# A change to a kernel

A Trainium2 kernel in Tile. Each change is traced through the code before it is run; then its result is given, and at the end why.

## The inputs

From the reference program:

~~~python
D_MODEL = 1024
BATCH = 1
SEQ = 256
DEPTH = 2
CHUNK = 64
N_A_LAYERS = DEPTH // 2
N_B_LAYERS = DEPTH - N_A_LAYERS
A_HEADS = 8
A_KEY_DIM = 128
A_VAL_DIM = D_MODEL // A_HEADS
A_FORGET_DIM = A_HEADS * A_KEY_DIM
A_IN_DIM = 2 * A_FORGET_DIM + 2 * D_MODEL
B_HEADS = 16
B_HEAD_DIM = D_MODEL // B_HEADS
B_DIM = B_HEADS * B_HEAD_DIM
B_PAST_CHUNKS = 8
B_BAND = (B_PAST_CHUNKS + 1) * CHUNK
REL_CLIP = 256
N_REL = REL_CLIP + CHUNK
FFN_DIM = -(-8 * D_MODEL // (3 * 256)) * 256
NORM_EPS = 1e-6
N_MOD = 6
MASK_VALUE = -1e30
MIN_FORGET = 1e-30
DEPTH_2 = 1
N_MIXERS = 4
N_HEADS = 16
GROUP_HEADS = N_HEADS // N_MIXERS
HEAD_DIM = D_MODEL // N_HEADS
GROUP_WIDTH = GROUP_HEADS * HEAD_DIM
MOBA_BLOCK = 256
MOBA_TOPK = 3
NSA_KV_HEADS = 1
NSA_CMP_LEN = 32
NSA_CMP_STRIDE = 16
NSA_CMP_HIDDEN = 2 * HEAD_DIM
NSA_SEL_BLOCK = 64
NSA_SEL_TOPN = 16
NSA_WINDOW = 512
DIFF_QK_DIM = HEAD_DIM // 2
SWA_KV_HEADS = 2
SWA_WINDOW = 128
D_FF = 4 * D_MODEL
CONV_WIDTH = 3
Q_BLOCK = 128
def setup_inputs(seed=0):
    out = dict(first_inputs(seed))
    for name, value in second_inputs(seed + 1).items():
        if name != "x":
            out[name + "_2"] = value
    return out
def setup_inputs(seed=0):
    import zlib
    import numpy as np
    out = dict(_drawn_inputs(seed))
    spreads = {}
    factors = {'norm_mix': 6.692,
     'norm_ffn': 4.598,
     'a_out_norm': 8.0,
     'kv_norm': 8.0,
     'kv_mod_b': 3.176,
     'attn_post_norm_2': 3.529,
     'ffn_pre_norm_2': 3.439,
     'ffn_post_norm_2': 52.672,
     'nsa_cmp_pos_k_2': 54.129,
     'nsa_cmp_b1_k_2': 200.0,
     'nsa_cmp_b1_v_2': 50.388,
     'diff_lambda_q1_2': 6.335,
     'diff_lambda_k1_2': 3.244,
     'diff_lambda_q2_2': 6.954,
     'diff_lambda_k2_2': 4.731,
     'diff_subln_2': 4.637,
     'swa_sinks_2': 117.296,
     'ffn_conv_b_2': 24.36,
     'nsa_cmp_w1_k_2': 3.253,
     'nsa_cmp_w2_k_2': 3.364,
     'nsa_cmp_pos_v_2': 6.331}
    for name, (base, spread) in spreads.items():
        noise = np.random.default_rng([zlib.crc32(name.encode()), seed]).standard_normal(out[name].shape)
        drawn = base * np.exp(spread * noise) if base else spread * noise
        out[name] = jnp.asarray(drawn.astype(out[name].dtype))
    for name, factor in factors.items():
        out[name] = (out[name] * factor).astype(out[name].dtype)
    return out
~~~

## The kernel

This version passes the check below. Parts that the changes do not touch are left out, as marked.

~~~python
import math
from contextlib import ExitStack
import numpy as np
import concourse.bass as bass
import concourse.tile as tile
from concourse import mybir
from concourse._compat import with_exitstack
F32 = mybir.dt.float32
F32R = mybir.dt.float32r
I32 = mybir.dt.int32
AF = mybir.ActivationFunctionType
OP = mybir.AluOpType
AX = mybir.AxisListType
P = 128
D = 1024
KT = 8
# ... lines 17 to 22 left out
RAW_BUFS = 7
WT_BUFS = 3
AHEAD = 2
UNIT = 1088
DEV = None
# ... lines 28 to 73 left out
    def __init__(self, k, w, pieces, raw=False):
        self.k, self.w, self.pieces, self.raw_only = k, w, pieces, raw
        self.raw = self.hi = self.lo = None
class Step:
    def __init__(self, fn, units=(), cost=1.0):
        self.fn, self.units, self.cost, self.before = fn, list(units), cost, None
def weave(main, side, start=0.0, end=1.0):
    if not side:
        return list(main)
    total = sum(s.cost for s in main)
    side_total = sum(s.cost for s in side)
    out, done, j, sdone = [], 0.0, 0, 0.0
    for m in main:
        while j < len(side) and done >= total * (start + (end - start) * sdone / side_total):
            out.append(side[j])
            sdone += side[j].cost
            j += 1
        out.append(m)
        done += m.cost
    out.extend(side[j:])
    return out
@with_exitstack
def kernel_body(ctx: ExitStack, tc: tile.TileContext, x, c, mod_w, mod_b, norm_mix, norm_ffn,
# ... lines 97 to 105 left out
    PE, DV, SC, GP, SY = nc.tensor, nc.vector, nc.scalar, nc.gpsimd, nc.sync
    PE, DV, SC, GP, SY = [DEV.wrap(e) if DEV else e for e in (PE, DV, SC, GP, SY)]
    cst = ctx.enter_context(tc.tile_pool(name="cst", bufs=1))
    big = ctx.enter_context(tc.tile_pool(name="big", bufs=1))
    wts = ctx.enter_context(tc.tile_pool(name="wts", bufs=1))
    wk = ctx.enter_context(tc.tile_pool(name="wk", bufs=2))
    phase = {}
    ps = ctx.enter_context(tc.tile_pool(name="ps", bufs=1, space=bass.MemoryType.PSUM))
    ctx.enter_context(tc.manual_schedule())
    def slot(i, dt=F32, w=2048):
        return big.tile([P, w], dt, name=f"s{i}", tag=f"s{i}", bufs=1)
    def bank(tag="b", bufs=3):
        return ps.tile([P, 512], F32, name="pb_" + tag, tag=tag, bufs=bufs)
# ... lines 119 to 125 left out
    def ph(w, name, bufs=2, dt=F32, tag=None):
        return phase["p"].tile([P, w], dt, name=name, tag=tag or name, bufs=bufs)
    def small(w, name, bufs=2, dt=F32):
        return wk.tile([P, w], dt, name=name, tag=name, bufs=bufs)
# ... lines 130 to 134 left out
    def emit_dma(u):
        u.raw = wts.tile([P, UNIT], F32, name="w_raw", tag="w_raw", bufs=RAW_BUFS)[:, :u.k * u.w]
        u.raw = u.raw.rearrange("p (k w) -> p k w", k=u.k)
# ... lines 138 to 140 left out
    def emit_conv(u):
# ... lines 142 to 144 left out
        raw = u.raw.rearrange("p k w -> p (k w)")
# ... lines 146 to 171 left out
    def run(steps):
        for st in steps:
# ... lines 174 to 176 left out
        for st in steps:
            pump()
            for u in st.units:
# ... lines 180 to 182 left out
            DEV and DEV.step(st)
            if st.before:
                st.before()
            st.fn(*st.units)
            for i, u in enumerate(st.units):
                if u.raw_only:
                    consumed[pos - len(st.units) + i] = True
                else:
                    state["used_w"] += 1
    def unit_A(w, r0, c0, k=4, width=256):
        ap = w[r0:r0 + k * P, c0:c0 + width].rearrange("(k p) m -> p k m", p=P)
        return Unit(k, width, [(0, width, ap)])
    def unit_row(w, r0):
        ap = w[r0:r0 + P, :].rearrange("(k p) m -> p k m", p=P)
        return Unit(1, D, [(0, D, ap)])
    def unit_gemv(w, r0, c0):
        ap = w[r0:r0 + P, c0:c0 + D].rearrange("(k p) m -> p k m", p=P)
        return Unit(1, D, [(0, D, ap)], raw=True)
    def mm3(o, whi, wlo, xhi, xlo, start, stop):
        PE.matmul(o, lhsT=whi, rhs=xhi, start=start, stop=False, skip_group_check=True)
        PE.matmul(o, lhsT=whi, rhs=xlo, start=False, stop=False, skip_group_check=True)
        PE.matmul(o, lhsT=wlo, rhs=xhi, start=False, stop=stop, skip_group_check=True)
    def lin_A(w, c0, act, evac):
        box = {}
        def half(i, u):
            if i == 0:
                box["p"] = bank()
            p = box["p"]
# ... lines 211 to 217 left out
        return [Step(lambda u: half(0, u), [unit_A(w, 0, c0)], 2.6),
                Step(lambda u: half(1, u), [unit_A(w, 512, c0)], 2.6)]
    def lin_B(w, c0, act, evac):
        box = {}
        def quarter(i, u):
            if i == 0:
                box["p"] = [acc_bank(), acc_bank()]
            xhi, xlo = act()
            for b in range(2):
                for k in range(2):
                    mm3(box["p"][b], xhi[:, 2 * i + k, P * b:P * b + P], xlo[:, 2 * i + k, P * b:P * b + P],
                        u.hi[:, k], u.lo[:, k], i == 0 and k == 0, i == 3 and k == 1)
            if i == 3:
                evac(box["p"])
        return [Step(lambda u, i=i: quarter(i, u), [unit_A(w, 256 * i, c0, 2, 512)], 2.6) for i in range(4)]
    def acc_pairs(acc, u, k_hi, k_lo, js, start, stop):
        for j in js:
            for m in (2 * j, 2 * j + 1):
                mm3(acc[j][:, 256 * (m % 2):256 * (m % 2) + 256], u.hi[:, 0, P * m:P * m + P],
                    u.lo[:, 0, P * m:P * m + P], k_hi, k_lo, start and m % 2 == 0, stop)
    def out_proj(w, ks, operand, evac):
        box = {}
        def first(i, u):
            if i == 0:
                box["a"] = [acc_bank() for _ in range(4)]
            hi, lo = operand(ks[i])
            acc_pairs(box["a"], u, hi, lo, range(4), i == 0, False)
        def last(ua, ub):
            n = len(ks)
            for j in range(4):
                for i, u in ((n - 2, ua), (n - 1, ub)):
                    hi, lo = operand(ks[i])
                    acc_pairs(box["a"], u, hi, lo, [j], False, i == n - 1)
                evac(j, box["a"][j])
        st = [Step(lambda u, i=i: first(i, u), [unit_row(w, P * ks[i])], 2.6) for i in range(len(ks) - 2)]
        st.append(Step(last, [unit_row(w, P * ks[-2]), unit_row(w, P * ks[-1])], 5.2))
        return st
    early = cst.tile([P, 256], F32, name="early")
    ident, mean_d = early[:, 0:128], early[:, 128:256]
    crow = cst.tile([KT, P], F32, name="crow")
    va = cst.tile([P, P], F32, name="va")
    vb = cst.tile([P, P], F32, name="vb")
    vc = cst.tile([P, P], F32, name="vc")
    va_t = cst.tile([P, P], F32, name="va_t")
    vb_t = cst.tile([P, P], F32, name="vb_t")
    vc_t = cst.tile([P, P], F32, name="vc_t")
# ... lines 264 to 269 stand in the diff
    pos_r = cst.tile([32, P], F32, name="pos_r")
    pos_t = cst.tile([P, 32], F32, name="pos_t")
    lam_v = cst.tile([P, 128], F32, name="lam_v")
    lam_s = cst.tile([P, 4], F32, name="lam_s")
    sinks_b = cst.tile([P, 4], F32, name="sinks_b")
    sinks_8 = cst.tile([P, 4], F32, name="sinks_8")
    neg_lam = lam_s[:, 2:3]
    def rows(ap):
        n = 1
        for d in ap.shape:
            n *= d
# ... lines 281 to 289 left out
    vb_list = [("kv_norm", kv_norm), ("kv_mod_b", kv_mod_b), ("a_lb", a_lb), ("a_out_norm", a_out_norm),
# ... lines 291 to 298 left out
    def vcol(n):
        o, r, _ = VB[n]
        return vb_t[:, o:o + r]
    modb = [va_t[:, 0:48], va_t[:, 48:96]]
    nmix = [va_t[:, 96:104], va_t[:, 104:112]]
    nffn = [va_t[:, 112:120], va_t[:, 120:128]]
    hbox = {}
    def hT():
        return hbox["h"]
    x_tok = [slot(5 + i)[:, :D] for i in range(2)]
    def load_early():
        SC.dma_start(crow, rows(c))
        SC.dma_start(early, t_early)
        for b in range(2):
            SC.dma_start(x_tok[b], x[0, P * b:P * b + P, :])
        SC.dma_start(va[0:96], rows(mod_b))
# ... lines 315 to 320 stand in the diff
        GP.dma_start(vc[0:96], rows(ffn_conv_w_2))
        for i in range(2):
            GP.dma_start(vb[vb_rows:vb_rows + 1, 64 * i:64 * i + 64], diff_subln_2)
        for i, w in enumerate((nsa_cmp_w2_k_2, nsa_cmp_w2_k_2, nsa_cmp_w2_v_2)):
            GP.dma_start(w2c[:, 64 * i:64 * i + 64], w[0])
        GP.dma_start(pos_r[:, 0:64], nsa_cmp_pos_k_2[0])
        GP.dma_start(pos_r[:, 64:128], nsa_cmp_pos_v_2[0])
        for i, w in enumerate((diff_lambda_q1_2, diff_lambda_q2_2, diff_lambda_k1_2, diff_lambda_k2_2)):
            GP.dma_start(lam_v[:, 32 * i:32 * i + 32], bass.AP(tensor=w.tensor, offset=w.offset, ap=[[0, P], [1, 32]]))
        GP.dma_start(sinks_b, bass.AP(tensor=swa_sinks_2.tensor, offset=swa_sinks_2.offset, ap=[[0, P], [1, 4]]))
# ... lines 331 to 337 stand in the diff
    def square(src, w=512):
        sq = small(512, "sq", 3)
        SC.activation(sq[:, :w], src, AF.Square)
        return sq
    def x_prep(j):
        if j == 0:
            hbox["h"] = slot(0).rearrange("p (k t) -> p k t", k=KT)
            st0["st"] = bank()
        p = acc_bank()
        for m in range(2):
            for b in range(2):
                PE.transpose(p[:, 256 * m + P * b:256 * m + P * b + P],
# ... lines 350 to 352 left out
        if j:
            stat_mm(st0["st"], st0["sq"], j - 1)
        st0["sq"] = sq
        if j == 3:
            stat_mm(st0["st"], sq, 3)
            st0["r"] = rstd_of(st0["st"][:, 0:256])
    def stat_mm(st, sq, j, n=4):
        for m in range(2):
            PE.matmul(st[:, 0:256], lhsT=mean_d, rhs=sq[:, 256 * m:256 * m + 256], start=j == 0 and m == 0,
                      stop=j == n - 1 and m == 1)
    def rstd_of(st, w=256, name="rstd", bufs=2):
        r = small(512, name, bufs)[:, :w]
        SC.activation(r, st, AF.Ln, bias=epsc, scale=1.0)
        SC.activation(r, r, AF.Exp, scale=-0.5)
        return r
    def vec_prep():
        p = bank()
        PE.transpose(p[:, 0:P], va, ident)
        DV.tensor_copy(va_t, p[:, 0:P])
    def vec_prep2():
        p = bank()
        n = vb_rows + 1
        PE.transpose(p[:, 0:n], vb[0:n], ident[0:n, 0:n])
        PE.transpose(p[:, P:P + 96], vc[0:96], ident[0:96, 0:96])
        PE.transpose(p[:, 256:288], pos_r, ident[0:32, 0:32])
# ... lines 378 to 381 left out
        DV.tensor_scalar(cols[:, 72:73], vb_t[:, vb_rows:vb_rows + 1], 1.0 - lam0, None, op0=OP.mult)
        DV.tensor_mul(lam_v[:, 0:64], lam_v[:, 0:64], lam_v[:, 64:128])
        DV.tensor_reduce(lam_s[:, 0:2], lam_v[:, 0:64].rearrange("p (i d) -> p i d", i=2), axis=AX.X, op=OP.add)
        SC.activation(lam_s[:, 0:2], lam_s[:, 0:2], AF.Exp)
        DV.tensor_sub(neg_lam, lam_s[:, 1:2], lam_s[:, 0:1])
        DV.tensor_scalar(sinks_8, sinks_b, 8.0, None, op0=OP.mult)
        DV.tensor_scalar(neg_lam, neg_lam, -lam0, None, op0=OP.add)
    def gemv(w, c0, dst, bias):
        box = {}
        def acc(k, u):
            if k == 0:
                box["g"] = bank("gv", 1)
            g = box["g"]
            for j in range(4):
                PE.matmul(g[32 * j:32 * j + 32, 0:256], lhsT=crep[:, k, :], rhs=u.raw[:, 0, 256 * j:256 * j + 256],
                          start=k == 0, stop=k == KT - 1, tile_position=(0, 32 * j))
            if k == KT - 1:
                box["s"] = small(256, "gsb", 2)
                SC.copy(box["s"], g[:, 0:256])
        def fin():
            p = bank()
            for i in range(2):
                PE.transpose(p[:, P * i:P * i + P], box["s"][:, P * i:P * i + P], ident)
            src = p[:, 0:256].rearrange("p (i j r) -> p j i r", i=2, j=4)[:, :, :, 0]
# ... lines 406 to 412 stand in the diff
    def a_col(dst, gain, sc):
        DV.scalar_tensor_tensor(dst, sc, 1.0, gain, op0=OP.add, op1=OP.mult)
    ubox = {}
    def apply(tag, slots, A, B, rstd):
        hi = slot(slots[0], F32R).rearrange("p (k t) -> p k t", k=KT)
        lo = slot(slots[1], F32R).rearrange("p (k t) -> p k t", k=KT)
        ubox[tag] = (hi, lo)
        ts = []
        for k in range(KT + 1):
            if k < KT:
                t = small(256, "nt", 3)
                ts.append(t)
                DV.scalar_tensor_tensor(t, hT()[:, k], A[:, k:k + 1], rstd, op0=OP.mult, op1=OP.mult)
                if B is None:
                    SC.copy(hi[:, k], t)
                else:
                    SC.activation(hi[:, k], t, AF.Identity, bias=B[:, k:k + 1], scale=1.0)
            if k:
                if B is None:
                    DV.tensor_sub(lo[:, k - 1], ts[k - 1], hi[:, k - 1].bitcast(F32))
                else:
                    DV.scalar_tensor_tensor(lo[:, k - 1], ts[k - 1], B[:, k - 1:k], hi[:, k - 1].bitcast(F32),
                                            op0=OP.add, op1=OP.subtract)
# ... lines 436 to 444 stand in the diff
                k = 2 * j + m
                DV.scalar_tensor_tensor(hT()[:, k], p[:, 256 * m:256 * m + 256], gate()[:, k:k + 1], hT()[:, k],
                                        op0=OP.mult, op1=OP.add)
            sq = square(hT()[:, 2 * j:2 * j + 2].rearrange("p k t -> p (k t)"))
            if j == 0:
                stat["p"] = bank()
                if tables:
                    exp_tables()
            stat[j] = sq
            stat_lag(j, [stat])
        return evac
    steps = []
    st0 = {}
# ... lines 458 to 460 left out
    def start_t():
        a_col(cols[:, 0:8], nmix[0], mod(0, 1))
        load_vectors()
    prep = [Step(vec_prep)] + [Step(lambda j=j: x_prep(j), [], 1.5) for j in range(4)]
    steps.append(Step(start_c))
    steps += weave(gemv_mod(0, 1) + [Step(start_t)] + gemv_mod(0, 0), prep, 0.2, 0.65)
    tab = {}
    LATE = 3 * P + 2 * 384 + 120 + 30 + 15
    late = cst.tile([P, LATE], F32, name="late")
# ... lines 470 to 473 left out
    one_lb, lb = cols[:, 8:16], cols[:, 16:24]
    def start_u():
        apply("u0", (1, 2), cols[:, 0:8], mod(0, 0), st0["r"])
        vec_prep2()
        open_phase("hg")
        tab["m"] = ph(12 * P, "mtab", 1, F32R)
        tab["p"] = ph(6 * 32, "pairm", 1, I32)
        GP.dma_start(tab["p"], t_pair)
        tab["raw"] = ph(4096, "x", 2)[:, 0:12 * P]
        GP.dma_start(tab["raw"], t_span)
        GP.dma_start(late, t_late)
        a = vcol("a_lb")
        z = small(KT, "lbz", 1)
        DV.tensor_sub(z, a, a)
        SC.activation(z, z, AF.Exp)
        r = small(KT, "lbr", 1)
# ... lines 490 to 492 left out
        DV.tensor_scalar(one_lb, lb, -1.0, 1.0, op0=OP.mult, op1=OP.add)
        DV.tensor_scalar(cols[:, 24:32], one_lb, -1.0, None, op0=OP.mult)
    steps.append(Step(start_u))
    T = {}
    wa = a_w_in[0]
    def start_hgrn():
        T["q"] = slot(3).rearrange("p (k t) -> p k t", k=KT)
        T["sg"] = slot(5).rearrange("p (k t) -> p k t", k=KT)
        T["k"] = slot(4).rearrange("p (k t) -> p k t", k=KT)
        T["f"] = slot(7).rearrange("p (k t) -> p k t", k=KT)
        v = slot(6)
        T["v"] = [v[:, 0:D], v[:, D:2 * D]]
    steps.append(Step(start_hgrn))
    for j in range(4):
        def ev_q(p, j=j):
            SC.activation(T["q"][:, 2 * j:2 * j + 2].rearrange("p k t -> p (k t)"), p, AF.Silu)
        steps += lin_A(wa, 256 * j, act("u0"), ev_q)
    for j in range(4):
        def ev_g(p, j=j):
            SC.activation(T["sg"][:, 2 * j:2 * j + 2].rearrange("p k t -> p (k t)"), p, AF.Silu)
        steps += lin_A(wa, 3072 + 256 * j, act("u0"), ev_g)
    for j in range(4):
        def ev_f(p, j=j):
            sg = small(512, "sig", 2)
            SC.activation(sg, p, AF.Sigmoid)
            for m in range(2):
                h = 2 * j + m
                s_ = sg[:, 256 * m:256 * m + 256]
                DV.tensor_scalar(T["f"][:, h], s_, one_lb[:, h:h + 1], lb[:, h:h + 1], op0=OP.mult, op1=OP.add)
                DV.tensor_scalar(T["k"][:, h], s_, cols[:, 24 + h:25 + h], one_lb[:, h:h + 1], op0=OP.mult,
                                 op1=OP.add)
        steps += lin_A(wa, 1024 + 256 * j, act("u0"), ev_f)
# ... lines 525 to 554 left out
    def hg_e(p, h, i):
# ... lines 556 to 558 left out
        for s in range(2):
            b = bank()
            c0 = 512 * s + (1024 if i == 1 and s == 0 else 0)
# ... lines 562 to 579 left out
    def hg_s(p, ls):
        b = acc_bank() if p < 3 else bank()
        if ls == (0,):
# ... lines 583 to 590 left out
            for h in range(2):
                PE.matmul(b[:, P * h:P * h + P], lhsT=X[p][:, h, 0, 0, :], rhs=X[p][:, h, 0, 1, :], start=True,
# ... lines 593 to 596 left out
        if ls == (1,):
            for a in range(4):
                g = X[p][:, a // 2, 1, a % 2, :]
                PE.matmul(b[0:64, 64 * a:64 * a + 64], lhsT=g[:, 0:64], rhs=g[:, 64:P], start=True, stop=True)
            SC.copy(ab[0:64, :, 64:P], b[0:64, 0:256].rearrange("p (a t) -> p a t", a=4))
            return
        if ls == (2,):
            for a in range(4):
                g = X[p][:, a // 2, 2, a % 2, :]
                for j in (0, 64):
                    PE.matmul(b[j:j + 32, 32 * a:32 * a + 32], lhsT=g[:, j:j + 32], rhs=g[:, j + 32:j + 64],
# ... lines 608 to 611 left out
        for i, l in enumerate(ls):
            for a in range(4):
# ... lines 614 to 618 left out
                for j in range(0, P, 32):
                    PE.matmul(b[j:j + 32, P * i + 32 * a:P * i + 32 * a + 32], lhsT=gl[:, j:j + 32],
# ... lines 621 to 629 left out
    def hg_pv(p):
        b = acc_bank() if p < 2 else bank("gv", 1)
        OP_[p] = b
        for h in range(2):
            vs = [T["v"][i][:, P * (2 * p + h):P * (2 * p + h) + P] for i in range(2)]
            PE.matmul(b[:, 256 * h:256 * h + P], lhsT=vs[0], rhs=AB[p][:, 256 * h:256 * h + P], start=True, stop=True)
            PE.matmul(b[:, 256 * h + P:256 * h + 256], lhsT=vs[0], rhs=A1[p][:, P * h:P * h + P], start=h == 0,
                      stop=False, skip_group_check=True)
            PE.matmul(b[:, 256 * h + P:256 * h + 256], lhsT=vs[1], rhs=AB[p][:, 256 * h + P:256 * h + 256],
                      start=False, stop=True, skip_group_check=True)
        OP_[p, "sq"] = square(b)
    def hg_n(p):
        if p == 0:
            T["ohi"] = slot(1, F32R).rearrange("p (k t) -> p k t", k=KT)
            T["olo"] = slot(2, F32R).rearrange("p (k t) -> p k t", k=KT)
        st = acc_bank() if p < 2 else bank()
        PE.matmul(st, lhsT=mean_h, rhs=OP_[p, "sq"], start=True, stop=True)
        r = rstd_of(st, 512)
        o = small(512, "sig", 2)
        DV.scalar_tensor_tensor(o, OP_[p], vcol("a_out_norm"), r, op0=OP.mult, op1=OP.mult)
# ... lines 650 to 654 left out
    def S_(f, *a, cost=1.0):
        return Step(lambda: f(*a), [], cost)
    hg = [S_(hg_load), S_(hg_lf, 0), v_steps[0], S_(hg_lf, 1), v_steps[1], S_(hg_t, 0), v_steps[2],
          v_steps[3]]
    es = [[S_(hg_e, p, h, i, cost=0.9) for h in range(2) for i in range(2)] for p in range(4)]
    hg += [es[0][0], es[0][1], v_steps[4], es[0][2], es[0][3], v_steps[5], S_(hg_t, 1)]
    hg += [S_(hg_g, 0, (0,), cost=0.1), S_(hg_g, 0, (1,), cost=0.1), v_steps[6], v_steps[7]]
    def hg_block(p):
        r = []
        for n, ls in enumerate(((0,), (1,), (2,), (3, 4), (5, 6), (7, 8))):
            for l in {0: (2,), 1: (3,), 2: (4, 5), 3: (6, 7)}.get(n, ()):
                r.append(S_(hg_g, p, (l,), cost=0.1))
            r.append(S_(hg_s, p, ls, cost=(0.4, 0.4, 0.4, 1.0, 1.0, 1.0)[n]))
            if p < 3 and n < 4:
                r.append(es[p + 1][n])
            if p < 2 and n == 1:
                r.append(S_(hg_lf, p + 2, cost=0.1))
            if p and n == 1:
                r.append(S_(hg_pv, p - 1, cost=1.9))
            if p and n == 3:
                r.append(S_(hg_n, p - 1, cost=0.9))
        if p < 3:
            r += [S_(hg_g, p + 1, (0,), cost=0.1), S_(hg_g, p + 1, (1,), cost=0.1)]
        if p < 2:
# ... lines 679 to 697 stand in the diff
        gu = []
        for r in range(rounds):
            def ev_gate(p, r=r):
                HB[r] = gated(r, p)
            def ev_up(p, r=r):
                HB[r] = hidden(HB[r], p)
            gate, up = lin_A(w_gate, c_gate + 256 * r, u, ev_gate), lin_A(w_up, c_up + 256 * r, u, ev_up)
            if mid:
                up[0].before = lambda r=r: mid(HB[r])
            gu.append(gate + up)
        box = {}
        def dn(r, i, un):
            if r == 0 and i == 0:
                box["a"] = [acc_bank() for _ in range(4)]
            hi, lo = HB[r]
            down(box["a"], un, hi[:, i], lo[:, i], r == 0 and i == 0)
        def dn_last(ua, ub):
            down_last(box["a"], (ua, ub), HB[rounds - 1])
        st = list(gu[0])
        for r in range(1, rounds):
            st += gu[r]
            for i in range(2):
                st.append(Step(lambda un, r=r, i=i: dn(r - 1, i, un), [unit_row(w_out, 256 * (r - 1) + P * i)], 2.6))
        st.append(Step(dn_last, [unit_row(w_out, 256 * (rounds - 1) + P * i) for i in range(2)], 5.2))
        return st
    def split_hidden(hid):
        hi = ph(512, "hhi", 2, F32R)
        lo = ph(512, "hlo", 2, F32R)
# ... lines 726 to 728 left out
    def swi_gate(r, g):
        sg = small(512, "sig", 2)
# ... lines 731 to 733 left out
        DV.tensor_mul(z, z, u)
        return split_hidden(z)
    def down_T(acc, un, hi, lo, start):
        acc_pairs(acc, un, hi, lo, range(4), start, False)
    def down_T_last(evac):
        def f(acc, us, h):
            for j in range(4):
                for i in range(2):
                    acc_pairs(acc, us[i], h[0][:, i], h[1][:, i], [j], False, i == 1)
                evac(j, acc[j])
# ... lines 744 to 752 stand in the diff
        src = bass.AP(tensor=rb.tensor, offset=rb.offset + (1 + 64 * i) * 16, ap=[[16, n], [D, 1], [1, D]])
        return Unit(1, D, [(0, D, src, 0, n)], raw=True)
    def bias_turn(i, u):
        if i == 0:
            A_["bias"] = ph(4096, "bias", 1).rearrange("p (h c) -> p h c", h=16)
            GP.memset(A_["bias"][0:64, :, 192:256], MASKED)
        n = P if i < 3 else 64
        for s in range(2):
            b = bank()
            PE.matmul(b[P - n:P], lhsT=flip[0:n, P - n:P], rhs=u.raw[0:n, 0, 512 * s:512 * s + 512], start=True,
                      stop=True)
            c0 = 64 * i + 32 * s
            SC.copy(A_["bias"][P - n:P, :, c0:c0 + 32], b[P - n:P].rearrange("p (c h) -> p h c", h=16))
# ... lines 766 to 775 stand in the diff
        v = slot(6)
# ... lines 777 to 790 stand in the diff
            A_["k", j] = ph(512, "lk", 2)
            SC.copy(A_["k", j], p)
        def ev_q1(p, j=j):
            A_["q", j] = ph(512, "lq", 2)
            SC.activation(A_["q", j], p, AF.Copy, scale=0.125)
        qk_steps.append(lin_A(kv_w, 256 * j, act("kv"), ev_k) + lin_A(b_w_q[0], 256 * j, act("u1"), ev_q1))
    def at_scores(qs, ks, alloc=acc_bank):
        bs = [alloc() for _ in qs]
        for i, (q_, k_) in enumerate(zip(qs, ks)):
            PE.matmul(bs[i][:, 0:P], lhsT=q_[:, 0:P], rhs=k_[:, 0:P], start=True, stop=True)
        for i, (q_, k_) in enumerate(zip(qs, ks)):
            PE.matmul(bs[i][:, P:384], lhsT=q_[:, P:S], rhs=k_, start=True, stop=True)
        return bs
    def add_max(t, mx, i, bs, b0, b1, init=-3e38):
        for blk, (cs, bias) in enumerate(((slice(0, P), b0), (slice(P, 384), b1))):
            DV.tensor_tensor_reduce(t[:, i, cs], bs[i][:, cs], bias, op0=OP.add, op1=OP.max, scale=1.0, scalar=init,
                                    accum_out=mx[:, 2 * blk + i:2 * blk + i + 1])
    def softmax2(t, mx, scale, sinks=None):
        sm = small(4, "sm", 3)
        DV.tensor_scalar(mx, mx, -scale, None, op0=OP.mult)
        for b in range(2):
            for i in range(2):
                cs = slice(0, P) if b == 0 else slice(P, 384)
                cc = 2 * b + i
                SC.activation(t[:, i, cs], t[:, i, cs], AF.Exp, bias=mx[:, cc:cc + 1], scale=scale,
                              accum_out=sm[:, cc:cc + 1])
        if sinks is not None:
            se = small(4, "se", 2)
# ... lines 819 to 824 left out
    def scale_rows(t, r):
        for b in range(2):
            for i in range(2):
                cs = slice(0, P) if b == 0 else slice(P, 384)
                GP.tensor_scalar(t[:, i, cs], t[:, i, cs], r[:, 2 * b + i:2 * b + i + 1], 1.0, op0=OP.mult,
                                 op1=OP.mult)
    def transpose_p(t, i, eng=None):
        b = bank()
        for j in range(3):
            PE.transpose(b[:, P * j:P * j + P], t[:, i, P * j:P * j + P], ident)
        pt = ph(384, "pt", 4)
        (eng or SC.copy)(pt, b[:, 0:384])
        return pt
    def pv(o, pt, v0, v1, start, stop):
        PE.matmul(o, lhsT=v0, rhs=pt[:, 0:S], start=start, stop=False, skip_group_check=True)
        PE.matmul(o[:, P:S], lhsT=v1, rhs=pt[:, S:384], start=False, stop=stop, skip_group_check=True)
# ... lines 841 to 843 left out
    def l1_scores(p):
# ... lines 845 to 847 left out
        t = ph(768, "att", 4).rearrange("p (i c) -> p i c", i=2)
        mx = small(4, "mx", 3)
        for e in range(2):
            bi = A_["bias"][:, 2 * p + e]
# ... lines 852 to 856 left out
    def l1_pv(p):
        if p == 0:
            A_["ohi"] = slot(5, F32R).rearrange("p (k t) -> p k t", k=KT)
            A_["olo"] = slot(7, F32R).rearrange("p (k t) -> p k t", k=KT)
        o = bank()
# ... lines 862 to 866 left out
    def pipeline(items, stages, offsets):
        slots = []
        for i in range(len(items) + max(offsets)):
            sl = []
            for st_, off in reversed(list(zip(stages, offsets))):
                if 0 <= i - off < len(items):
                    sl.append(S_(st_, items[i - off], cost=0.8))
            slots.append(sl)
        return slots
    at = pipeline(list(range(8)), [l1_scores, l1_tr, l1_pv], [0, 2, 3])
    oproj = out_proj(b_w_o[0], list(range(KT)), lambda k: (A_["ohi"][:, k], A_["olo"][:, k]),
                     residual(lambda: mod(1, 2), stC))
    steps += qk_steps[0]
    for j in range(1, 4):
# ... lines 881 to 890 stand in the diff
    stE, stF = {}, {}
    def final_residual(j, p):
        for m in range(2):
            k = 2 * j + m
            DV.scalar_tensor_tensor(hT()[:, k], p[:, 256 * m:256 * m + 256], mod(1, 5)[:, k:k + 1], hT()[:, k],
                                    op0=OP.mult, op1=OP.add)
        sq = square(hT()[:, 2 * j:2 * j + 2].rearrange("p k t -> p (k t)"))
        sf = ph(768, "att", 4)[:, 0:512]
        for m in range(2):
            k = 2 * j + m
            SC.activation(sf[:, 256 * m:256 * m + 256], hT()[:, k], AF.Square, scale=vcol("final_norm")[:, k:k + 1])
        if j == 0:
            stD["p"], stE["p"] = bank(), bank()
            exp_tables()
        stD[j], stE[j] = sq, sf
# ... lines 906 to 911 stand in the diff
        DV.tensor_mul(t, t, r1)
        r2 = rstd_of(t)
        DV.tensor_mul(r2, r1, r2)
        DV.tensor_mul(cols[:, 64:72], vcol("final_norm"), vcol("attn_pre"))
        apply("b2", (1, 2), cols[:, 64:72], None, r2)
        for k in range(KT):
            DV.scalar_tensor_tensor(hT()[:, k], hT()[:, k], vcol("final_norm")[:, k:k + 1], r1, op0=OP.mult,
                                    op1=OP.mult)
        s3, s4, s5 = slot(3), slot(4), slot(5)
        for i, n in enumerate(("mq", "mk", "nq", "dq")):
            B_[n] = s3[:, 512 * i:512 * i + 512].rearrange("p (m t) -> p m t", m=2)
# ... lines 923 to 930 left out
        B_["hi"] = slot(6, F32R).rearrange("p (k t) -> p k t", k=KT)
        B_["lo"] = slot(7, F32R).rearrange("p (k t) -> p k t", k=KT)
    wi = w_in_2[0]
    def win_units(parts, kk=4):
        us = []
        for i in range(KT // kk):
            pcs, o = [], 0
            for c0, w in parts:
                ap = wi[P * kk * i:P * kk * (i + 1), c0:c0 + w]
# ... lines 940 to 943 left out
    def lin_At(parts, evac, kk=4):
        box = {}
        us = win_units(parts, kk)
        nt = us[0].w // P
        def part(i, u):
            if i == 0:
                box["p"] = [bank() for _ in range((nt + 1) // 2)]
            xhi, xlo = ubox["b2"]
            for k in range(kk):
                g = kk * i + k
                for n in range(nt):
                    mm3(box["p"][n // 2][:, 256 * (n % 2):256 * (n % 2) + 256], u.hi[:, k, P * n:P * n + P],
                        u.lo[:, k, P * n:P * n + P], xhi[:, g], xlo[:, g], g == 0 and n % 2 == 0, g == KT - 1)
            if i == len(us) - 1:
                evac(box["p"])
        return [Step(lambda u, i=i: part(i, u), [us[i]], 0.33 * kk * nt) for i in range(len(us))]
    def lin_Bt(parts, evac):
        box = {}
        us = win_units(parts)
        w = us[0].w
        def half(i, u):
            if i == 0:
                if w > 256:
                    box["p"] = [bank()[:, 0:w] for _ in range(2)]
                else:
                    b = bank()
                    box["p"] = [b[:, 0:w], b[:, w:2 * w]]
            xhi, xlo = ubox["b2"]
            for k in range(4):
                for b in range(2):
                    mm3(box["p"][b], xhi[:, 4 * i + k, P * b:P * b + P], xlo[:, 4 * i + k, P * b:P * b + P],
                        u.hi[:, k], u.lo[:, k], i == 0 and k == 0 and (b == 0 or w > 256), i == 1 and k == 3)
            if i == 1:
                evac(box["p"])
        return [Step(lambda u, i=i: half(i, u), [us[i]], 2.6) for i in range(2)]
    def ev_pair(name):
        def f(p):
            SC.copy(B_[name].rearrange("p m t -> p (m t)"), p[0])
        return f
    def ev_v2(name):
        def f(p):
            for b in range(2):
                SC.copy(B_[name][:, b], p[b])
# ... lines 987 to 994 left out
    def ev_u6(p):
        for b in range(2):
            SC.copy(B_["v6"][:, b], p[b])
        g = ph(24, "gates", 1)
        B_["gates"] = g.rearrange("p (b h j) -> p b h j", b=2, h=4)
        gv = g.rearrange("p (b w) -> p b w", b=2)
        SC.activation(gv, B_["v6"][:, :, 128:140], AF.Exp, scale=-1.0)
        DV.tensor_scalar(g, g, 1.0, None, op0=OP.add)
# ... lines 1003 to 1039 left out
    def m_pv(p):
        o = bank()
        for e in range(2):
            c0 = 64 * (2 * p + e)
# ... lines 1044 to 1054 left out
        DV.tensor_scalar(rb, rb, neg_lam, None, op0=OP.mult)
# ... lines 1056 to 1062 left out
    def d_pv(p):
        o = bank("gv", 1)
        for e in range(2):
            c0 = 64 * (2 * p + e)
# ... lines 1067 to 1070 left out
    def d_norm(p):
        st = bank()
# ... lines 1073 to 1119 left out
    def c_sc():
# ... lines 1121 to 1132 left out
        m8 = small(8, "m8", 1)
        r8 = small(8, "r8", 1)
        DV.tensor_reduce(m8, s8, axis=AX.X, op=OP.max)
# ... lines 1136 to 1140 left out
        DV.tensor_reduce(r8, s8, axis=AX.X, op=OP.add)
        DV.tensor_scalar(r8, r8, 1e-30, None, op0=OP.max)
# ... lines 1143 to 1149 left out
    def c_tr():
        B_["cpt"] = ph(1024, "cpt", 1)
        for e in range(2):
            b = bank()
            for g in range(4):
                PE.transpose(b[0:15, P * g:P * g + P], B_["cp"][:, 4 * e + g, :], ident)
            SC.copy(B_["cpt"][0:15, 512 * e:512 * e + 512], b[0:15])
    def n_sc(it):
        p, j = it
        k_ = B_["nks" if j == 1 else "nkw"]
        bs = at_scores([head_rows(B_["nq"][:, p], e) for e in range(2)], [head_rows(k_, e) for e in range(2)], bank)
# ... lines 1161 to 1166 left out
    def n_pv(it):
        p, j = it
        if j == 1:
            B_["no", p] = bank("gv", 1)
            for e in range(2):
                PE.matmul(B_["no", p][64 * e:64 * e + 64, 0:S], lhsT=B_["vc"][0:15, :],
# ... lines 1173 to 1175 left out
        c0 = 0 if j == 1 else 64
        for e in range(2):
            pv(o[64 * e:64 * e + 64, 0:S], B_["pt", ("n", it)][e], B_["v6"][:, 0, c0:c0 + 64],
               B_["v6"][:, 1, c0:c0 + 64], False, j == 2)
        if j == 2:
            finish_pair(o[:, 0:S], 2 + p)
    def s_sc(p):
        k_ = B_["sk0" if p == 0 else "sk1"]
        bs = at_scores([head_rows(B_["sq"][:, p], e) for e in range(2)], [head_rows(k_, e) for e in range(2)], bank)
# ... lines 1185 to 1187 left out
    def s_pv(p):
        o = bank("gv", 1)
        for e in range(2):
            c0 = 140 + 64 * p
            pv(o[64 * e:64 * e + 64, 0:S], B_["pt", ("s", p)][e], B_["v6"][:, 0, c0:c0 + 64],
               B_["v6"][:, 1, c0:c0 + 64], True, True)
        finish_pair(o[:, 0:S], 6 + p)
    cmp_ = [S_(c_x, cost=0.3)] + [Step(lambda u, j=j: c_hid(j, u), [unit_w1(j)], 0.6) for j in range(4)] + \
        [S_(f, cost=0.5) for f in (c_sum, c_act, c_kv, c_sc, c_tr)]
# ... lines 1197 to 1208 left out
              DQ_SCALE if kind == "d" else 0.125)
    mx_ = pipeline(items, [lambda it: f_sc[it[0]](it[1]), ab_step, tr2, lambda it: f_pv[it[0]](it[1])], [1, 0, 3, 4])
    for i in range(2):
        mx_[7 + i].insert(0, S_(d_norm, i, cost=0.4))
    def f2_evac(j, p):
        B_["y", j] = p
        sq = square(p)
        if j == 0:
            stF["p"] = bank()
        stF[j] = sq
# ... lines 1219 to 1224 stand in the diff
        for j in range(4):
            for m in range(2):
                k = 2 * j + m
                t = small(256, "nt", 3)
                DV.scalar_tensor_tensor(t, B_["y", j][:, 256 * m:256 * m + 256], vcol("attn_post")[:, k:k + 1], r,
                                        op0=OP.mult, op1=OP.mult)
                DV.tensor_add(hT()[:, k], hT()[:, k], t)
            sq = square(hT()[:, 2 * j:2 * j + 2].rearrange("p k t -> p (k t)"))
            stat_mm(st, sq, j)
        apply("f2", (1, 2), vcol("ffn_pre"), None, rstd_of(st[:, 0:256]))
    def conv_gate(r, g):
        z = small(512, "sig", 2)
        for m in range(2):
            f = 2 * r + m
            gm, zm = g[:, 256 * m:256 * m + 256], z[:, 256 * m:256 * m + 256]
            SC.activation(zm, gm, AF.Identity, bias=vcol("conv_b")[:, f:f + 1], scale=vc_t[:, 64 + f:65 + f])
            DV.scalar_tensor_tensor(zm[:, 1:256], gm[:, 0:255], vc_t[:, 32 + f:33 + f], zm[:, 1:256], op0=OP.mult,
                                    op1=OP.add)
            DV.scalar_tensor_tensor(zm[:, 2:256], gm[:, 0:254], vc_t[:, f:f + 1], zm[:, 2:256], op0=OP.mult,
                                    op1=OP.add)
# ... lines 1245 to 1247 left out
    def down_B(acc, un, hi, lo, start, tbs=(0, 1), stop=False):
        for b in tbs:
            for i in range(2):
                mm3(acc[2 * b + i], hi[:, P * b:P * b + P], lo[:, P * b:P * b + P],
                    un.hi[:, 0, 512 * i:512 * i + 512], un.lo[:, 0, 512 * i:512 * i + 512], start, stop)
    def down_B_last(acc, us, h):
        exp_tables()
        for b in range(2):
            for f in range(2):
                down_B(acc, us[f], h[0][:, f], h[1][:, f], False, (b,), f == 1)
            ss = small(2, "ss", 2)
            for i in range(2):
                sq = small(512, "sq", 3)
                SC.activation(sq, acc[2 * b + i], AF.Square, accum_out=ss[:, i:i + 1])
            m = small(1, "ms", 2)
            DV.tensor_add(m, ss[:, 0:1], ss[:, 1:2])
            SC.activation(m, m, AF.Ln, bias=epsc, scale=1.0 / D)
            SC.activation(m, m, AF.Exp, scale=-0.5)
            for i in range(2):
                o = ph(512, "ot", 4)
                DV.scalar_tensor_tensor(o, acc[2 * b + i], m, B_["grow"][:, 512 * i:512 * i + 512], op0=OP.mult,
                                        op1=OP.mult)
                DV.tensor_add(o, o, B_["xtok"][b][:, 512 * i:512 * i + 512])
                SY.dma_start(out[0, P * b:P * b + P, 512 * i:512 * i + 512], o)
    def x_tok_step(b, j):
        if j == 0:
            B_.setdefault("xtok", []).append(slot(3 + b)[:, 0:D])
        p = bank("gv", 1)
        for i in range(4):
            PE.transpose(p[:, P * i:P * i + P], hT()[:, 4 * j + i, P * b:P * b + P], ident)
        SC.copy(B_["xtok"][b][:, 512 * j:512 * j + 512], p)
    def grow_load():
        B_["grow"] = ph(D, "grow", 1)
        GP.dma_start(B_["grow"], bass.AP(tensor=ffn_post_norm_2.tensor, offset=ffn_post_norm_2.offset,
                                         ap=[[0, P], [1, D]]))
    steps.append(Step(b2_start))
    steps += mx_[0] + p_mq + p_mk + p_mv
    steps += weave(p_dq + p_dk + p_dv, mx_[1] + mx_[2])
    steps += weave(p_nq + p_u5 + p_u6, mx_[3] + mx_[4])
    steps += weave(p_sq + p_sk, cmp_ + mx_[5] + mx_[6])
    steps += weave(mx_[7] + mx_[8] + mx_[9] + mx_[10], proj[:4])
    steps += weave(mx_[11] + mx_[12] + mx_[13], proj[4:6]) + proj[6:]
    steps.append(Step(f2_start))
    f2 = ffn(ffn_w_gate_2[0], 0, ffn_w_up_2[0], 0, ffn_w_down_2[0], 16, act("f2"), conv_gate, mul_hidden, down_B, down_B_last, conv_gelu)
    steps += weave(f2, [S_(grow_load)] + [S_(x_tok_step, b, j) for b in range(2) for j in range(2)], 0.1, 0.7)
    run(steps)
    phase["cm"].__exit__(None, None, None)
_INS = ["x", "c", "mod_w", "mod_b", "norm_mix", "norm_ffn", "ffn_w_in", "ffn_w_out", "a_w_in", "a_w_out",
        "a_lb", "a_out_norm", "kv_norm", "kv_mod_w", "kv_mod_b", "kv_w", "b_w_q", "b_w_o", "b_rel_bias",
# ... lines 1297 to 1317 left out
~~~

## The check

Each version is built for the chip and then run in the instruction-level simulator with its race detector on. The run must end, and the outputs must be finite and agree with the reference within bounds. A version can fail by a data race, a semaphore race, a deadlock, NaN or inf, wrong values, a read of memory that it has not written, or a refusal by the build. The simulator fills memory that was never written with NaN and refuses most reads of bytes that still belong to an earlier tile. Tile gives a tile its slot at its first write; tiles of one tag take their slots in the order in which the code first writes them, while other ready work may be reordered; a deadlock over slots is found when the kernel is built.

## Change 1, to the kernel above

~~~diff
--- before.py
+++ after.py
@@ -264,6 +264,8 @@
     modT = [cst.tile([P, 48], F32, name="mod0"), cst.tile([P, 48], F32, name="mod1")]
     kvmodT = cst.tile([P, 16], F32, name="kvmod")
     crep = cst.tile([P, KT, 32], F32, name="crep")
+    ca = cst.tile([P, KT], F32, name="ca")
+    ones = cst.tile([P, 1], F32, name="ones")
     epsc = cst.tile([P, 1], F32, name="epsc")
     cols = cst.tile([P, 80], F32, name="cols")
     w2c = cst.tile([P, 192], F32, name="w2c")
@@ -315,6 +317,7 @@
         SC.dma_start(va[96:112], rows(norm_mix))
         SC.dma_start(va[112:128], rows(norm_ffn))
         DV.memset(epsc, EPS)
+        DV.memset(ones, 1.0)
     def load_vectors():
         for n, (o, r, ap) in VB.items():
             GP.dma_start(vb[o:o + r], ap)
@@ -331,7 +334,6 @@
     def c_prep():
         p = bank()
         PE.transpose(p[:, 0:KT], crow, ident[0:KT, 0:KT])
-        ca = small(KT, "ca", 1)
         SC.activation(ca, p[:, 0:KT], AF.Silu)
         exp_tables()
         DV.tensor_copy(crep, ca[:, :, None].to_broadcast([P, KT, 32]))
@@ -406,7 +408,23 @@
             DV.tensor_add(dst.rearrange("p (j i) -> p j i", j=4), src, bias.rearrange("p (j i) -> p j i", j=4))
         st = [Step(lambda u, k=k: acc(k, u), [unit_gemv(w, P * k, c0)], 0.5) for k in range(KT)]
         return st + [Step(fin, [], 0.5)]
-    def gemv_mod(layer, i):
+    def gemv_v(w, c0, dst, bias):
+        box = {}
+        def acc(k, u):
+            w_ = u.raw[:, 0]
+            if k == 0:
+                box["a"] = ph(D, "gacc", 1)
+                DV.tensor_scalar(box["a"], w_, ca[:, 0:1], None, op0=OP.mult)
+            else:
+                DV.scalar_tensor_tensor(box["a"], w_, ca[:, k:k + 1], box["a"], op0=OP.mult, op1=OP.add)
+        def fin():
+            p = bank()
+            for i in range(8):
+                PE.matmul(p[:, i:i + 1], lhsT=box["a"][:, P * i:P * i + P], rhs=ones, start=True, stop=True)
+            DV.tensor_add(dst, p[:, 0:8], bias)
+        st = [Step(lambda u, k=k: acc(k, u), [unit_gemv(w, P * k, c0)], 0.5) for k in range(KT)]
+        return st + [Step(fin, [], 0.5)]
+    def gemv_mod(layer, i, gemv=gemv):
         return gemv(mod_w[layer], D * i, modT[layer][:, 8 * i:8 * i + 8], modb[layer][:, 8 * i:8 * i + 8])
     def mod(layer, i):
         return modT[layer][:, 8 * i:8 * i + 8]
@@ -436,9 +454,20 @@
     def act(tag):
         return lambda: ubox[tag]
     def stat_lag(j, stats):
-        for i in ((), (), (0,), (1, 2, 3))[j]:
+        for i in ((), (), (0,), (1, 2), (3,))[j]:
             for st in stats:
                 stat_mm(st["p"], st[i], i)
+    def barrier(stat, fill):
+        def f():
+            stat_lag(4, [stat])
+            stat["r"] = rstd_of(stat["p"][:, 0:256])
+        return fill[:2] + [Step(f)] + fill[2:]
+    def late_fin(groups, lag=2):
+        out = []
+        for g in groups:
+            fin = out.pop() if out else None
+            out += g[:lag] + ([fin] if fin else []) + g[lag:]
+        return out
     def residual(gate, stat, tables=False):
         def evac(j, p):
             for m in range(2):
@@ -679,19 +708,20 @@
             r.append(S_(hg_t, p + 2, cost=0.5))
         return r
     hgb = hg_block(0) + hg_block(1) + hg_block(2)
-    steps += hg + weave(hgb, gemv_mod(0, 2) + gemv_mod(0, 3) + gemv_mod(0, 4))
+    g05 = gemv_mod(0, 5)
+    hgs = late_fin([gemv_mod(0, 2), gemv_mod(0, 3), gemv_mod(0, 4), g05[:2]])
+    steps += hg + weave(hgb, hgs)
     stA = {}
     aproj = out_proj(a_w_out[0], list(range(KT)), lambda k: (T["ohi"][:, k], T["olo"][:, k]),
                      residual(lambda: mod(0, 2), stA))
     steps += weave(hg_block(3), aproj[:4]) + [S_(hg_pv, 3), aproj[4], S_(hg_n, 3)] + aproj[5:]
     def apply_ffn(tag, slots, layer, stat, off_col):
         def f():
-            r = rstd_of(stat["p"][:, 0:256])
             if layer == 0:
                 open_phase("mid")
             A = cols[:, off_col:off_col + 8]
             a_col(A, nffn[layer], mod(layer, 4))
-            apply(tag, slots, A, mod(layer, 3), r)
+            apply(tag, slots, A, mod(layer, 3), stat["r"])
         return Step(f)
     def ffn(w_gate, c_gate, w_up, c_up, w_out, rounds, u, gated, hidden, down, down_last, mid=None):
         HB = {}
@@ -744,9 +774,9 @@
         return f
     stB, stC, stD = {}, {}, {}
     A_ = {}
-    kv_gemv = gemv(kv_mod_w, 0, kvmodT[:, 0:8], vcol("kv_mod_b")[:, 0:8]) + \
-        gemv(kv_mod_w, D, kvmodT[:, 8:16], vcol("kv_mod_b")[:, 8:16])
-    steps += [apply_ffn("f0", (1, 2), 0, stA, 32)]
+    kv_gemv = [gemv_v(kv_mod_w, D * i, kvmodT[:, 8 * i:8 * i + 8], vcol("kv_mod_b")[:, 8 * i:8 * i + 8])
+               for i in range(2)]
+    steps += barrier(stA, g05[2:8]) + [apply_ffn("f0", (1, 2), 0, stA, 32), g05[8]]
     def unit_bias(i):
         rb = b_rel_bias[0]
         n = P if i < 3 else 64
@@ -766,10 +796,11 @@
     bias_steps = [Step(lambda u, i=i: bias_turn(i, u), [unit_bias(i)], 1.7) for i in range(4)]
     f0 = ffn(ffn_w_in[0], 0, ffn_w_in[0], FFN, ffn_w_out[0], 11, act("f0"), swi_gate, mul_hidden, down_T,
              down_T_last(residual(lambda: mod(0, 5), stB, True)))
-    steps += weave(f0, gemv_mod(0, 5) + bias_steps + kv_gemv + gemv_mod(1, 0) + gemv_mod(1, 1) + gemv_mod(1, 2), 0.02, 0.9)
+    steps += weave(f0, late_fin(kv_gemv + [gemv_mod(1, 0, gemv_v), gemv_mod(1, 1, gemv_v), bias_steps]), 0.02, 0.9)
+    g12 = gemv_mod(1, 2)
+    steps += barrier(stB, g12[:6])
     def kv_start():
-        r = rstd_of(stB["p"][:, 0:256])
-        st0["r1"] = r
+        r = stB["r"]
         a_col(cols[:, 40:48], vcol("kv_norm"), kvmodT[:, 8:16])
         a_col(cols[:, 48:56], nmix[1], mod(1, 1))
         apply("kv", (1, 2), cols[:, 40:48], kvmodT[:, 0:8], r)
@@ -777,14 +808,14 @@
         A_["v"] = [v[:, 0:D], v[:, D:2 * D]]
     steps.append(Step(kv_start))
     def u1_start():
-        apply("u1", (3, 4), cols[:, 48:56], mod(1, 0), st0["r1"])
+        apply("u1", (3, 4), cols[:, 48:56], mod(1, 0), stB["r"])
     kv_v = []
     for j in range(2):
         def ev_v1(pp, j=j):
             for b in range(2):
                 SC.copy(A_["v"][b][:, 512 * j:512 * j + 512], pp[b])
         kv_v += lin_B(kv_w, D + 512 * j, act("kv"), ev_v1)
-    steps += kv_v[:2] + [Step(u1_start)] + weave(kv_v[2:], gemv_mod(1, 3), 0.1, 0.9)
+    steps += kv_v[:2] + g12[6:] + [Step(u1_start)] + weave(kv_v[2:], gemv_mod(1, 3), 0.1, 0.9)
     qk_steps = []
     for j in range(4):
         def ev_k(p, j=j):
@@ -881,10 +912,11 @@
         steps += weave(qk_steps[j], at[2 * j - 2] + at[2 * j - 1])
     steps += weave(at[6] + at[7], gemv_mod(1, 4))
     steps += weave(at[8] + at[9] + at[10], oproj[:4]) + oproj[4:]
-    steps += [apply_ffn("f1", (1, 2), 1, stC, 56)]
+    g15 = gemv_mod(1, 5)
+    steps += barrier(stC, g15[:6]) + [apply_ffn("f1", (1, 2), 1, stC, 56)]
     f1 = ffn(ffn_w_in[1], 0, ffn_w_in[1], FFN, ffn_w_out[1], 11, act("f1"), swi_gate, mul_hidden, down_T,
              down_T_last(lambda j, p: final_residual(j, p)))
-    steps += weave(f1, gemv_mod(1, 5), 0.02, 0.5)
+    steps += weave(f1, g15[6:], 0.02, 0.3)
     B_ = {}
     DQ_SCALE = float(np.float32(32 ** -0.5))
     SL = [_slopes(i) for i in range(4)]
@@ -906,6 +938,7 @@
         stat_lag(j, [stD, stE])
     def b2_start():
         open_phase("b2")
+        stat_lag(4, [stD, stE])
         r1 = rstd_of(stD["p"][:, 0:256])
         t = small(512, "sig", 2)[:, 0:256]
         DV.tensor_mul(t, stE["p"][:, 0:256], r1)
@@ -1219,6 +1252,7 @@
         stat_lag(j, [stF])
     proj = out_proj(w_out_2[0], [0, 1, 4, 5, 2, 3, 6, 7], lambda k: (B_["hi"][:, k], B_["lo"][:, k]), f2_evac)
     def f2_start():
+        stat_lag(4, [stF])
         r = rstd_of(stF["p"][:, 0:256])
         st = bank()
         sq_prev = None
~~~

### Trace

1. The diff, hunk by hunk:
   - `ca` ([128, 8]) and `ones` ([128, 1]) become `cst` tiles.
   - `DV.memset(ones, 1.0)` is added in `load_early`.
   - `c_prep` drops its local `ca`.
   - `gemv_v` is new: a phase tile `gacc` with bufs=1, and eight one-column matmuls into a `b` bank. `gemv_mod` gains a `gemv` parameter.
   - `stat_lag` becomes five entries long. `barrier` and `late_fin` are new list builders.
   - Group `gemv_mod(0, 5)` is split: two steps into `hgs`, six into `barrier(stA, ...)`, and the last after `apply_ffn`.
   - The kv vectors, (1,0) and (1,1) use `gemv_v`, woven into `f0` through `late_fin`.
   - `gemv_mod(1, 2)` and `gemv_mod(1, 5)` are split around barriers, and `r` now comes from `stat["r"]`.
   - `b2_start` and `f2_start` call `stat_lag(4, ...)`.

2. Are the new constants written before they are read? `ca` is written whole by `SC.activation(ca, p[:, 0:KT], AF.Silu)` in `c_prep`. `ones` is written by the memset in `load_early`. Their first new readers are in `f0`. The `ph` and `gemv` names exist by then, and the default `gemv=gemv` binds the `gemv` function defined above. Whether `start_c` calls both functions is on left-out lines, but the unchanged use of `crep` and `epsc` needs them.

3. Is the arithmetic of `gemv_v` right? At k=0, `box["a"]` = W[p, :]·ca[p, 0]; k=1 adds W[128+p, :]·ca[p, 1]; k=7 ends the sum. `fin` then contracts the 128 partitions against `ones`: column i takes columns 128i..128i+127, so `p[:, i]` holds output 128i+m on partition m, the layout `modT` columns need. Each matmul has start=True on its own column. Clearing bits does not clear data, and nothing accumulates afterwards, so the eight results stand. `DV.tensor_add(dst, p[:, 0:8], bias)` has one PSUM input, which is legal. The values close.

4. `stat_lag`: entries give j=2 → (0), j=3 → (1, 2), j=4 → (3). Each index 0..3 is counted once, provided 4 is called. `barrier` calls it for stA, stB and stC; `b2_start` for stD and stE; `f2_start` for stF. `sq` has three buffers, and at j=3 indices 1, 2 and 3 are the ones alive, so it is just enough. All six sums close.

5. `late_fin` by hand for the first `hgs` groups: the nine steps of (0,2) go in; then its `fin` is popped, followed by (0,3) acc 0 and acc 1, that `fin`, then acc 2..7 and its own fin. For the `gemv` kind, does acc 0 of the next group collide with the delayed `fin`? The `gv` bank was last read by `SC.copy(box["s"], g[:, 0:256])` at k=7, before the next group's acc 0. `fin` reads `gsb`, which has two buffers. That place closes.

6. What of the fourth group, `g05[:2]`? Its k=0 step runs `box["g"] = bank("gv", 1)` and writes it with start=True. The tile stays in use up to k=7, whose `SC.copy` is in `g05[2:8]`, placed in `barrier(stA, g05[2:8])` after all of `aproj`. In between come `weave(hg_block(3), aproj[:4])` and `S_(hg_pv, 3)`. `hg_block(3)` includes `S_(hg_pv, p - 1)`, that is `hg_pv(2)`, and it runs `b = acc_bank() if p < 2 else bank("gv", 1)`. With p=2 this takes tag `gv`, which has one slot.

7. So is the slot free at `hg_pv(2)`? It is held by the (0,5) tile, first written earlier. The tile can be released only after g05's matmuls k=2..7 and the copy. These are written after `hg_pv(2)`, `hg_n(2)`, aproj steps 4 and later, and the residual. On the PE stream in code order, `hg_pv(2)`'s matmul waits for a release that a later matmul on the same stream must produce. `hg_pv(3)` takes the same tag again. Nothing printed frees the bank before then; before the change, every group inside that weave had finished by k=7.

8. Could reordering rescue it? The kernel enters `tc.manual_schedule()`, whose name points to the written order being kept; its behaviour is not printed. If PE work could be moved, g05's k=2..7 need raw weights which `run` fetches after the eight `aproj` units. `aproj[4]` needs `T["ohi"][:, 4]`, hence `hg_n(2)` and `hg_pv(2)`. With `WT_BUFS = 3`, units 4, 5 and 6 can be converted; unit 7 plus g05's six would fill all seven `w_raw` slots. An escape would need the whole run of later work pulled ahead, across `AHEAD = 2`, on left-out lines. It is not something to count on.

9. The second group list, in `f0`: `late_fin(kv_gemv + [...])` places acc 0 of the second kv group before `fin` of the first. acc 0 runs `ph(D, "gacc", 1)` and writes through `DV.tensor_scalar(box["a"], ...)`. The first group's `fin` still reads the earlier `gacc` as lhsT in eight matmuls. One slot: the second tile's first write waits for matmuls placed two side steps later. Side steps of 0.5 cost are about 3 main cost units apart (0.88 × 171.6 / 24.8 × 0.5), so `f0` steps lie between. Those include `swi_gate` and `mul_hidden`, with `DV.tensor_mul(z, z, u)`, queued on DV behind the blocked acc 0. VectorE's queue is strict FIFO by the Trainium skill's TensorE page, so in written order these cannot pass. PE's down matmuls need their results; were those matmuls to come before the delayed `fin`, PE would not reach it. The same overlap repeats at (1,0) and (1,1). This is a second slot knot, independent of the first.

10. Remaining places. `g12` and `g15` hold `gv` across `kv_start`, `kv_v[:2]` and `apply_ffn`, none of which takes `gv` in printed lines. `u1_start` follows the end of `g12`. `b2_start` opens its phase and only then calls `stat_lag(4, [stD, stE])`, where `stE[3]` is `ph(768, "att", 4)[:, 0:512]` from the phase just left. `open_phase` is left out; a closed pool's tile read there is a possible fault, but it lies far later in the program.

11. Weighing: the arithmetic is sound. The `gv` knot of steps 6 and 7 is met first and holds on any schedule keeping the written PE order; the `gacc` knot of step 9 comes next. The read after `open_phase` ranks third, as its deciding lines are hidden. The forecast is a deadlock over slots, found when the kernel is built.

Verdict before the run: it deadlocks (chance of passing: 8 in 100).

### Result

The version deadlocked.

~~~text
DeadlockException: Deadlock detected!
Tile pb_gv_2232 (needed by I-2233, InstMatmult from kernel.py::664) is waiting for a slot of tag 'gv' of pool 'ps' (bufs=1); all of that tag's slots are held by pb_gv_2070.
Tile w_raw_2269 (needed by I-2270, InstDMACopy from kernel.py::140) is waiting for a slot of tag 'w_raw' (without tag= or offset=, a tile's tag is its name) of pool 'wts' (bufs=7); all of that tag's slots are held by w_raw_2056, w_raw_2075, w_raw_2091, w_raw_2093, w_raw_2095, w_raw_2097, w_raw_2213.
If the tiles on a line above must be live at the same time, raise bufs= for their tag or give some of them another tag.
  line 1348, in kernel: with tile.TileContext(nc) as tc:
~~~

## Trying a fix

Steps 6 and 7 found it: `pb_gv_2232` is the `gv` tile of `hg_pv(2)`, `pb_gv_2070` the one opened by `g05[:2]`; the seven full `w_raw` slots (waiting: `w_raw_2269`) likely follow. The patch also mends the `gacc` knot of step 9 and the late read of step 10.

~~~diff
--- before.py
+++ after.py
@@ -412,14 +412,17 @@
         box = {}
         def acc(k, u):
-            w_ = u.raw[:, 0]
             if k == 0:
-                box["a"] = ph(D, "gacc", 1)
-                DV.tensor_scalar(box["a"], w_, ca[:, 0:1], None, op0=OP.mult)
-            else:
-                DV.scalar_tensor_tensor(box["a"], w_, ca[:, k:k + 1], box["a"], op0=OP.mult, op1=OP.add)
+                box["a"] = [ph(512, n, 2) for n in ("lk", "lq")]
+            for i, a in enumerate(box["a"]):
+                w_ = u.raw[:, 0, 512 * i:512 * i + 512]
+                if k == 0:
+                    DV.tensor_scalar(a, w_, ca[:, 0:1], None, op0=OP.mult)
+                else:
+                    DV.scalar_tensor_tensor(a, w_, ca[:, k:k + 1], a, op0=OP.mult, op1=OP.add)
         def fin():
             p = bank()
             for i in range(8):
-                PE.matmul(p[:, i:i + 1], lhsT=box["a"][:, P * i:P * i + P], rhs=ones, start=True, stop=True)
+                PE.matmul(p[:, i:i + 1], lhsT=box["a"][i // 4][:, P * (i % 4):P * (i % 4) + P], rhs=ones, start=True,
+                          stop=True)
             DV.tensor_add(dst, p[:, 0:8], bias)
         st = [Step(lambda u, k=k: acc(k, u), [unit_gemv(w, P * k, c0)], 0.5) for k in range(KT)]
@@ -710,5 +713,5 @@
     hgb = hg_block(0) + hg_block(1) + hg_block(2)
     g05 = gemv_mod(0, 5)
-    hgs = late_fin([gemv_mod(0, 2), gemv_mod(0, 3), gemv_mod(0, 4), g05[:2]])
+    hgs = late_fin([gemv_mod(0, 2), gemv_mod(0, 3), gemv_mod(0, 4)])
     steps += hg + weave(hgb, hgs)
     stA = {}
@@ -777,5 +780,5 @@
     kv_gemv = [gemv_v(kv_mod_w, D * i, kvmodT[:, 8 * i:8 * i + 8], vcol("kv_mod_b")[:, 8 * i:8 * i + 8])
                for i in range(2)]
-    steps += barrier(stA, g05[2:8]) + [apply_ffn("f0", (1, 2), 0, stA, 32), g05[8]]
+    steps += barrier(stA, g05[:8]) + [apply_ffn("f0", (1, 2), 0, stA, 32), g05[8]]
     def unit_bias(i):
         rb = b_rel_bias[0]
@@ -938,6 +941,6 @@
         stat_lag(j, [stD, stE])
     def b2_start():
+        stat_lag(4, [stD, stE])
         open_phase("b2")
-        stat_lag(4, [stD, stE])
         r1 = rstd_of(stD["p"][:, 0:256])
         t = small(512, "sig", 2)[:, 0:256]
~~~

All eight accumulations of (0,5) now follow `hg_pv(3)`, so no `gv` tile spans it. Two 512-wide halves under `lk` and `lq`, two buffers each, let the next vector start before the delayed `fin`, and replace the 4 KiB `gacc`. Those tags are idle until attention. `stE[3]` is read before its phase closes. The risk is `pump` and left-out lines, chiefly eight raw units queued before the converted ones of `f0`, beside seven `w_raw` slots. Chance of passing: 80 in 100.

The patched version passed the check.

In the printed steps nothing takes `gv` while g05 holds it, and the pass agrees; the patched version was not run on a chip. The `gv` edit cures the fault. It gives up the start of (0,5) inside `hgs`, and with it the delay of the `fin` of (0,4). No run tested the other hunks alone: "the `gacc` knot of step 9" is no proven fault, and "the late read of step 10" guesses at the left-out `open_phase`. The link to `w_raw` also rests on left-out lines. The full raw slots may be part of the knot and need not only follow from it: the later accumulations of g05 write a tile that already has its slot, so either the kept written order or their missing raw loads held them behind `hg_pv(2)`, and nothing printed tells which.

## Why change 1 failed

The deciding rule stands in the section on the check: a tile takes its slot at its first write, in code order within its tag. A tag with one slot therefore cannot hold an open accumulation across another user's first write if the accumulation ends only behind that user. Before change 1, all of `gemv_mod(0, 5)` stood in the `f0` weave, after both `hg_pv` calls that take `gv`.

On a chip. The build stops while the instructions are being ordered, so no program exists and nothing reaches a chip.

The trace in hindsight. Steps 6 and 7 decided it, and the message confirms the `gv` pair.

Step 9 goes too far where it says flatly "This is a second slot knot, independent of the first." Its argument, "in written order these cannot pass", needs the build to keep the written order. Other ready work may be reordered before the engine's queue is fixed, and what `manual_schedule` does to that is not printed. Step 11 repeats the claim with "comes next". The message names no `gacc` tile, and the patched version changed that tile too, so its pass does not support a knot there.

Step 10 called `stE[3]` only a possible fault, resting on the left-out `open_phase`. The patched version moved the read, so its pass does not bear the doubt out.

Step 8 rested on left-out lines and a guess about `manual_schedule`; its worry over raw slots fits the second line of the message, but its unit count was not run.

To carry over. When a group that holds a one-slot PSUM tag is split across a step list, list every other user of that tag between its first write and its last read, and check whether the loads it still needs queue behind the blocked work in another limited tag.
